# A change to a kernel

A Trainium2 kernel in Tile. Each change is traced through the code before it is run; then its result is given, and at the end why.

## The inputs

From the reference program:

~~~python
D_MODEL = 1024
BATCH = 1
SEQ = 1024
DEPTH = 1
MLA_HEADS = 8
MLA_Q_LORA = 256
MLA_KV_LORA = 128
MLA_NOPE_DIM = 64
MLA_ROPE_DIM = 32
MLA_V_DIM = 64
ROPE_THETA = 10000.0
Q_BLOCK = 128
SC_DIM = 256
SC_WIDTH = 3
SSD_HEADS = 4
SSD_HEAD_DIM = 64
SSD_GROUPS = 2
SSD_STATE = 128
SSD_CONV_WIDTH = 4
SSD_CHUNK = 128
FFN_DIM = 2816
FFN_CONV_WIDTH = 3
NORM_EPS = 1e-6
MLA_QK_DIM = MLA_NOPE_DIM + MLA_ROPE_DIM
MLA_OUT = MLA_HEADS * MLA_V_DIM
SSD_DIM = SSD_HEADS * SSD_HEAD_DIM
SSD_CONV_DIM = SSD_DIM + 2 * SSD_GROUPS * SSD_STATE
SSD_IN = SSD_DIM + SSD_CONV_DIM + SSD_HEADS
IN_WIDTHS = (MLA_Q_LORA, MLA_KV_LORA, MLA_ROPE_DIM, SC_DIM, SC_DIM, SC_DIM, SSD_IN)
IN_SPLITS = tuple(int(v) for v in np.cumsum(IN_WIDTHS)[:-1])
D_IN = sum(IN_WIDTHS)
D_MIX = MLA_OUT + SC_DIM + SSD_DIM
kernel_name = "hybrid_mla_shortconv_ssd_convffn"
~~~

The reference program's inputs, by name, type and shape:

~~~text
x: float32 [1, 1024, 1024]
positions: int32 [1, 1024]
norm_mix_pre: float32 [1, 1024]
norm_mix_post: float32 [1, 1024]
norm_ffn_pre: float32 [1, 1024]
norm_ffn_post: float32 [1, 1024]
w_in: float32 [1, 1024, 2212]
mla_q_norm: float32 [1, 256]
mla_w_q_up: float32 [1, 256, 768]
mla_kv_norm: float32 [1, 128]
mla_w_kv_up: float32 [1, 128, 1024]
sc_conv_w: float32 [1, 3, 256]
ssd_conv_w: float32 [1, 4, 768]
ssd_conv_b: float32 [1, 768]
ssd_dt_bias: float32 [1, 4]
ssd_a_log: float32 [1, 4]
ssd_d: float32 [1, 4]
ssd_norm: float32 [1, 256]
w_out: float32 [1, 1024, 1024]
ffn_w_up: float32 [1, 1024, 5632]
ffn_conv_w: float32 [1, 3, 5632]
ffn_conv_b: float32 [1, 5632]
ffn_w_down: float32 [1, 2816, 1024]
~~~

## The kernel

This version passes the check below. Parts that the changes do not touch are left out, as marked.

~~~python
import math
from contextlib import ExitStack
import concourse.bass as bass
import concourse.tile as tile
from concourse import mybir
from concourse._compat import with_exitstack
F32 = mybir.dt.float32
F32R = mybir.dt.float32r
BF16 = mybir.dt.bfloat16
I32 = mybir.dt.int32
AF = mybir.ActivationFunctionType
ALU = mybir.AluOpType
PSUM = bass.MemoryType.PSUM
DRAM = bass.MemoryType.DRAM
D = 1024
T = 1024
H = 8
# ... lines 18 to 21 left out
FFN = 2816
# ... lines 23 to 26 left out
NT = T // 128
NJ = FFN // 128
# ... lines 29 to 37 left out
def trunk(ctx: ExitStack, tc: tile.TileContext, x, xt, pos, cp, cst, amask, gains, wqkv, win, wqn, wqr, wkn,
          wv, wout, wup, wdn, out):
    nc = tc.nc
    pe, act, dve, pool, sp = nc.tensor, nc.scalar, nc.vector, nc.gpsimd, nc.sync
    def newpool(stack, name, bufs=1, **kw):
        if kw.get("space") is not DRAM:
            kw.setdefault("reuse_waits", "tile")
        return stack.enter_context(tc.tile_pool(name=name, bufs=bufs, **kw))
    const = newpool(ctx, "const")
    small = newpool(ctx, "small")
    wst = newpool(ctx, "wst")
# ... lines 49 to 61 left out
    def load_raw(src, w=1024):
        if more and more[2] % 3 == 2:
            raw = more[0].tile([128, 1024], F32, name="xraw")
        else:
            raw = wst.tile([128, 1024], F32, name="raw", bufs=2)
        if more:
            more[2] += 1
        sp.dma_start(out=raw[:, 0:w], in_=src)
        return raw
    more = []
    def split_w(raw, w=1024, eng=None):
        if more and more[1] % 4 == 3:
            hi = more[0].tile([128, 1024], F32R, name="xhi")
            lo = more[0].tile([128, 1024], F32R, name="xlo")
        else:
            hi = wst.tile([128, 1024], F32R, name="whi", bufs=3)
            lo = wst.tile([128, 1024], F32R, name="wlo", bufs=3)
# ... lines 79 to 81 left out
        (eng or pool).tensor_tensor(out=lo[:, 0:w], in0=raw[:, 0:w], in1=hi[:, 0:w].bitcast(F32), op=ALU.subtract)
        return hi, lo
    def load_w(src, w=1024):
        return split_w(load_raw(src, w), w)
    def mm3(ps, ah, al, bh, bl, start, stop):
        pe.matmul(ps, ah, bh, start=start, stop=False)
        pe.matmul(ps, ah, bl, start=False, stop=False)
        return pe.matmul(ps, al, bh, start=False, stop=stop)
    def rsqrt(sp_, v, n, tag, bufs=2):
# ... lines 91 to 102 left out
    def rsqrt_act(sp_, v, n, tag, bufs=2):
        y = sp_.tile([128, n], F32, name=tag + "_y", bufs=bufs)
        t = sp_.tile([128, n], F32, name=tag + "_t", bufs=bufs)
        act.activation(t, v, AF.Sqrt)
        dve.reciprocal(out=y, in_=t)
        dve.tensor_tensor(out=t, in0=y, in1=y, op=ALU.mult)
        dve.scalar_tensor_tensor(out=t, in0=t, scalar=-0.5, in1=v, op0=ALU.mult, op1=ALU.mult)
        dve.scalar_tensor_tensor(out=y, in0=t, scalar=1.5, in1=y, op0=ALU.add, op1=ALU.mult)
        return y
# ... lines 112 to 123 left out
    def bank(tag="sk"):
# ... lines 125 to 138 left out
    def mean_square(t):
        xk = st1.tile([128, D], F32, name="xk", bufs=4)
        junk = st1.tile([128, D], BF16, name="junk", bufs=1)
        sp.dma_start(out=xk, in_=x[t * 128:(t + 1) * 128, :])
        act.activation(junk, xk, AF.Square, accum_out=x_ss[:, t:t + 1])
# ... lines 144 to 163 left out
        act.activation(hs, ang, AF.Sin, scale=0.5)
# ... lines 165 to 167 left out
    with ExitStack() as g0:
        st = newpool(g0, "st0")
# ... lines 170 to 173 left out
        for _ in range(10):
# ... lines 175 to 218 left out
        sp.dma_start(out=dr, in_=sb)
        sp.dma_start(out=dst, in_=dr.rearrange("a b -> (a b)").partition_broadcast(dst.shape[0]))
    col_to_rows(rx, NT, small, rB, "rx")
    with ExitStack() as g2:
        st = newpool(g2, "st2")
# ... lines 224 to 229 left out
        sp.dma_start(out=rope_d, in_=tb)
        jk = st.tile([128, 256], BF16, name="jk")
# ... lines 232 to 235 left out
        v2 = st.tile([128, 2, NT], F32, name="v2")
# ... lines 237 to 251 left out
        for i in range(3):
            g = par("qn", i) if i < 2 else par("kvn")
            for hf in range(2):
# ... lines 255 to 260 left out
                dh, dl = qkvT[i][:, 0, ts], qkvT[i][:, 1, ts]
# ... lines 262 to 269 left out
        lo, hi = slice(0, 16), slice(16, 32)
        for a_, b_, op in ((lo, hi, ALU.subtract), (hi, lo, ALU.add)):
# ... lines 272 to 282 left out
        sp.dma_start(out=krope_d, in_=ks.bitcast(F32))
# ... lines 284 to 288 left out
    xp = newpool(a, "xp")
    xbc = [xp.tile([128, 2, T], F32, name=f"xbc{i}") for i in range(3)]
    marks = []
    def in_tile(src, after=None):
# ... lines 293 to 312 left out
    s_ = al.tile([128, 32], F32, name="s_")
    s2 = al.tile([128, 32], F32, name="s2")
# ... lines 315 to 342 left out
    sp.dma_start(out=acs_d.rearrange("c h l -> (c h) l"), in_=acr)
    for i in range(6):
        u = in_tile(win[i], last_sq if i == 2 else None)
        if i == 1:
            tc.add_manual_dep(first_tr.ins, marks[2].ins.name,
                              mybir.DependencyInfo(mybir.DependencyClass.NoSync, mybir.DependencyReason.DATA),
                              reason="the norms of c_q and c_kv take that long")
        acc = ut.tile([128, T], F32, name="acc", bufs=1)
        act.activation(acc, u, AF.Identity, scale=par("sdw", i * 4 + 3), bias=par("sdb", i))
# ... lines 352 to 356 left out
    with ExitStack() as g4:
        st = newpool(g4, "st4")
# ... lines 359 to 366 left out
        for hf in range(2):
            ts = slice(hf * 512, (hf + 1) * 512)
            pp = [bank(), bank()]
            for j in range(2):
                cs = slice(j * 128, (j + 1) * 128)
                for k in range(2):
                    mm3(pp[j], whv[:, k, cs], wlv[:, k, cs], qT[k][:, 0, ts], qT[k][:, 1, ts], k == 0, k == 1)
            for j in range(2):
                t1 = st.tile([128, 512], F32, name="t1", bufs=2)
                t2 = st.tile([128, 512], F32, name="t2", bufs=1)
# ... lines 377 to 381 left out
                dve.tensor_tensor(out=qr[:, 1, :], in0=t1, in1=qr[:, 0, :].bitcast(F32), op=ALU.subtract)
                sp.dma_start(out=qrope_d[j, :, :, ts], in_=qr.bitcast(F32))
    ss = ExitStack()
# ... lines 385 to 389 left out
    for c in range(NT):
        cs = slice(c * 128, (c + 1) * 128)
        aB = sd.tile([128, 4, 128], F32, name="aB", bufs=2)
        sp.dma_start(out=aB, in_=acs_d[c].rearrange("h l -> (h l)").partition_broadcast(128))
# ... lines 394 to 396 left out
        for h in range(4):
            dve.scalar_tensor_tensor(out=dg[:, h, :], in0=aB[:, h, :], scalar=acs[:, c * 4 + h:c * 4 + h + 1],
                                     in1=maskT, op0=ALU.subtract, op1=ALU.add)
        act.activation(dg, dg, AF.Exp)
        px = bank()
        for i in range(2):
            pe.transpose(px[:, i * 128:(i + 1) * 128], xs[:, i, cs], ident)
        for i in range(2):
            pe.transpose(px[:, 256 + i * 128:256 + (i + 1) * 128], Bm[:, i, cs], ident)
# ... lines 406 to 408 left out
        if c < NT - 1:
            bt = sd.tile([128, 256], F32, name="bt")
            act.copy(bt, px[:, 256:512])
            xe = sd.tile([128, 4, 64], F32, name="xe")
            dve.tensor_tensor(out=xe, in0=xd, in1=dg[:, :, 127:128].broadcast_to([128, 4, 64]), op=ALU.mult)
        psc = bank()
        for g in range(2):
            pe.matmul(psc[:, g * 128:(g + 1) * 128], Bm[:, g, cs], Cm[:, g, cs], start=True, stop=True)
        M = dg
        dve.tensor_tensor(out=M.rearrange("p (g r) l -> p g r l", g=2),
                          in0=psc[:, 0:256].rearrange("p (g l) -> p g l", g=2).unsqueeze(2).broadcast_to(
                              [128, 2, 2, 128]),
                          in1=dg.rearrange("p (g r) l -> p g r l", g=2), op=ALU.mult)
        if c > 0:
            Cd = sd.tile([128, 4, 128], F32, name="Cd")
            dve.tensor_tensor(out=Cd.rearrange("p (g r) l -> p g r l", g=2),
                              in0=Cm[:, :, cs].unsqueeze(2).broadcast_to([128, 2, 2, 128]),
                              in1=eB.rearrange("p (g r) l -> p g r l", g=2), op=ALU.mult)
        py = bank()
# ... lines 428 to 432 left out
        if c < NT - 1:
            pst = bank()
# ... lines 435 to 441 left out
            else:
                dve.tensor_tensor(out=new, in0=prev, in1=eB[:, :, 127:128].broadcast_to([128, 4, 64]), op=ALU.mult)
                dve.tensor_tensor(out=new, in0=new, in1=pv, op=ALU.add)
            prev = new
        for i in range(2):
            dve.scalar_tensor_tensor(out=yz[:, i, cs], in0=xs[:, i, cs], scalar=par("dsk", i),
                                     in1=py[:, i * 128:(i + 1) * 128], op0=ALU.mult, op1=ALU.add)
            dve.tensor_tensor(out=yz[:, i, cs], in0=yz[:, i, cs], in1=y[6 + i][:, cs], op=ALU.mult)
        sq = sd.tile([128, 2, 128], F32, name="sq")
        act.activation(sq, yz[:, :, cs], AF.Square)
        for i in range(2):
            pe.matmul(py[:, 256:258], sq[:, i, :], ones, start=i == 0, stop=i == 1)
        dve.tensor_scalar(out=vs[:, c:c + 1], in0=py[:, 256:257], scalar1=1.0 / 256, scalar2=EPS, op0=ALU.mult,
                          op1=ALU.add)
# ... lines 456 to 460 left out
    ss.close()
    for i in range(2):
# ... lines 463 to 465 left out
        acc = ut.tile([128, T], F32, name="acc", bufs=1)
        act.activation(acc, uc, AF.Copy, scale=par("scw", i * 3 + 2))
        taps(acc, uc, "scw", i, 3)
        ub = in_tile(win[10 + 3 * i])
        dve.tensor_tensor(out=y[4 + i], in0=acc, in1=ub, op=ALU.mult)
    a.close()
# ... lines 472 to 474 left out
    b = ExitStack()
    psb = newpool(b, "psb", bufs=2, space=PSUM)
    def sbank(tag):
        return psb.tile([128, 512], F32, name=tag, bufs={"po": 1, "pt": 3, "S": 4}[tag])
# ... lines 479 to 486 left out
    sp.dma_start(out=mstrip, in_=amask)
    for i in range(2):
        sp.dma_start(out=Kt[i][rope0[i]:rope0[i] + ROPE].bitcast(F32), in_=krope_d)
# ... lines 490 to 495 left out
    raw = load_raw(wv, 512)
    act.copy(wvb[0], raw[:, 0:512])
    pool.tensor_tensor(out=wvb[1], in0=raw[:, 0:512], in1=wvb[0].bitcast(F32), op=ALU.subtract)
    def values(q, V, g):
        t = 2 * g
        pv = sbank("pt")
        for u in range(2):
            ts = slice((t + u) * 128, (t + u + 1) * 128)
            ds = slice(q * 256, (q + 1) * 256)
# ... lines 505 to 507 left out
        act.copy(V[:, t:t + 2, :, 0:64], pvv)
        dve.tensor_tensor(out=V[:, t:t + 2, :, 64:128], in0=pvv, in1=V[:, t:t + 2, :, 0:64].bitcast(F32),
                          op=ALU.subtract)
# ... lines 511 to 516 left out
    def first_rows(K, hf, src):
        ts = slice(hf * 512, (hf + 1) * 512)
        act.copy(K[0:64, 0, ts], src[0:64, :])
        return dve.tensor_tensor(out=K[0:64, 1, ts], in0=src[0:64, :], in1=K[0:64, 0, ts].bitcast(F32),
                                 op=ALU.subtract)
    def project(pr):
        cs = slice(pr * 128, (pr + 1) * 128)
# ... lines 524 to 526 left out
        for hf in range(2):
            ts = slice(hf * 512, (hf + 1) * 512)
            pk = sbank("S")
            mm3(pk, wkh[:, cs], wkl[:, cs], kvT[:, 0, ts], kvT[:, 1, ts], True, True)
            if pr:
                act.copy(kst[:, ts], pk)
            else:
                first_rows(Kt[0], hf, pk)
                rest.append((kst, ts, pk))
        for hf in range(2):
            ts = slice(hf * 512, (hf + 1) * 512)
            pq_ = sbank("S")
            for k in range(2):
                mm3(pq_, wqh[:, k, cs], wql[:, k, cs], qT[k][:, 0, ts], qT[k][:, 1, ts], k == 0, k == 1)
            if pr:
                act.copy(qst[:, ts], pq_)
            else:
                last = first_rows(Qt[0], hf, pq_)
                rest.append((qst, ts, pq_))
        for dst, ts, ps in rest:
            (dve.tensor_copy if dst is qst else act.copy)(dst[64:128, ts], ps[64:128, :])
        stage[pr] = kst, qst
        return None if pr else last
    def prepare(h):
        pr, eo = divmod(h, 2)
        if eo == 0:
            last = project(pr)
        K, Q = Kt[eo], Qt[eo]
        rows = slice(eo * 64, eo * 64 + 64)
        for dst, src in ((K, stage[pr][0]), (Q, stage[pr][1])) if h else ():
            pool.tensor_copy(dst[rows, 0, :], src[rows, :])
            last = pool.tensor_tensor(out=dst[rows, 1, :], in0=src[rows, :], in1=dst[rows, 0, :].bitcast(F32),
                                      op=ALU.subtract)
        for j in range(2):
            r0 = rope0[eo] + 16 * j
            sp.dma_start(out=Q[r0:r0 + 16].bitcast(F32), in_=qrope_d[j, 16 * h:16 * (h + 1)])
        return last
    def a8(own):
        return own.tile([128, 4, 512], F32R, name="a8", bufs=3 if own is keep else 11)
    ysp = {}
    def split_y(tp, kh, own):
        ts = slice(tp * 256, (tp + 1) * 256)
        w_ = ysp[tp, kh] = a8(own)
        for k in range(4):
            act.copy(w_[:, k, 0:256], y[4 * kh + k][:, ts])
            dve.tensor_tensor(out=w_[:, k, 256:512], in0=y[4 * kh + k][:, ts], in1=w_[:, k, 0:256].bitcast(F32),
                              op=ALU.subtract)
    def scores(h, g):
# ... lines 575 to 578 left out
        for jj in range(2):
            j = 2 * g + jj
            n = (j + 1) * 128
            qs = slice(j * 128, (j + 1) * 128)
            p = wk_.tile([128, T], F32, name="P", bufs=7)
            first = n if n <= 512 else min(512, n - 256)
            for c, (c0, e_) in enumerate(((0, first), (first, n - first))[:1 + wide]):
                S = sbank("S")
                w = max(256, e_)
                last_score[0] = mm3(S[:, 0:w], Q[:, 0, qs], Q[:, 1, qs], K[:, 0, c0:c0 + w], K[:, 1, c0:c0 + w], True, True)
                dve.tensor_tensor_reduce(out=p[:, c0:c0 + e_], in0=S[:, 0:e_],
                                         in1=mstrip[:, T - n + c0:T - n + c0 + e_], scale=1.0, scalar=-3e38,
                                         op0=ALU.add, op1=ALU.max, accum_out=m[:, 2 * c + jj:2 * c + jj + 1])
            P.append(p)
# ... lines 593 to 596 left out
        for jj in range(2):
            j = 2 * g + jj
            n = (j + 1) * 128
            last_exp[0] = act.activation(P[jj][:, 0:n], P[jj][:, 0:n], AF.Exp, scale=SCALE, bias=m[:, jj:jj + 1],
                                         accum_out=lsum[:, h, j:j + 1])
        return P
    def transposed(P, g, kk):
        pt = sbank("pt")
        if kk == g:
# ... lines 606 to 610 left out
            sl = slice(128, 512)
            parts = ((2 * g, 256), (2 * g + 1, 0))
        else:
# ... lines 614 to 620 left out
            sl = slice(0, 512)
            parts = ((2 * kk, 0), (2 * kk + 1, 256))
        act.copy(pth[:, sl], pt[:, sl])
        dve.tensor_tensor(out=ptl[:, sl], in0=pt[:, sl], in1=pth[:, sl].bitcast(F32), op=ALU.subtract)
        return pth, ptl, parts
    def weighted(h, g, kk, V, pth, ptl, parts):
        last = orders[h == H - 1].index(g) % 2
        if not last and kk == 0:
            po[0] = sbank("po")
        o = po[0][:, (g % 2) * 256:(g % 2 + 1) * 256]
        for z, (kb, c0) in enumerate(parts):
            pe.matmul(o, V[:, kb, h % 4, :], pth[:, c0:c0 + 256], start=kk == 0 and z == 0, stop=False)
            pe.matmul(o, V[:, kb, h % 4, :], ptl[:, c0:c0 + 256], start=False, stop=kk == g and z == 1)
        if last and kk == g:
# ... lines 635 to 637 left out
            act.copy(tmp, po[0][64:128, :])
            dve.tensor_tensor(out=y[pr][eo * 64:eo * 64 + 64, G * 512:(G + 1) * 512], in0=po[0][0:64, :], in1=tmp,
                              op=ALU.add)
            if eo and G == (h < H - 1):
                normalise(pr)
    def normalise(pr):
        if pr == 3:
            raw = [load_raw(wout[k]) for k in (4, 5)]
            with tc.issue_after(prepared.ins):
                for k in (4, 5):
                    wk[k] = split_w(raw[k - 4])
# ... lines 649 to 657 left out
        rows_out[0] = sp.dma_start(out=ld.rearrange("a (j q) -> (a j) q", q=128), in_=lr)
        lB = wk_.tile([128, T], F32, name="lB")
        for eo in range(2):
            spread[0] = sp.dma_start(out=lB[eo * 64:(eo + 1) * 64, :], in_=ld[eo].partition_broadcast(64))
# ... lines 662 to 667 left out
    def drain(n):
        while len(queue) > n:
            weighted(*queue.pop(0))
    prepared = prepare(0)
    orders = (0, 1, 2, 3), (3, 2, 1, 0)
    steps = [(h, g) for h in range(H) for g in orders[h == H - 1]]
    ahead = [scores(*steps[i]) for i in range(1)]
    for i, (h, g) in enumerate(steps):
        if i % 4 == 0:
            if h % 4 == 0:
# ... lines 678 to 681 left out
                with tc.issue_after(last_score[0].ins):
# ... lines 683 to 686 left out
        if i + 1 < len(steps):
            ahead.append(scores(*steps[i + 1]))
        P = ahead.pop(0)
        for kk in range(g + 1):
            queue.append((h, g, kk, V, *transposed(P, g, kk)))
            drain(2)
    drain(0)
    b.close()
    ac = newpool(acts, "ac", bufs=11)
    more.extend((newpool(acts, "wx"), 2, 0))
    cpool = ExitStack()
    psc = newpool(cpool, "psc", space=PSUM)
    def cbank():
        return psc.tile([128, 512], F32, name="cb", bufs=6)
    x2_d = dram.tile([T, D], F32, name="x2_d")
    cw = ExitStack()
    split_y(1, 1, ac)
    split_y(3, 1, ac)
    with tc.issue_after(rows_out[0].ins), tc.issue_after(last_exp[0].ins):
        wk[6] = load_w(wout[6])
    with tc.issue_after(spread[0].ins):
# ... lines 708 to 710 left out
    ypool_s.close()
    rs_ = ExitStack()
# ... lines 713 to 715 left out
    gpost = cgp.tile([128, D], F32, name="gpost")
    sp.dma_start(out=gpost, in_=gains[0].partition_broadcast(128))
    cwk = newpool(cw, "cwk")
    gpre = cwk.tile([128, D], F32, name="gpre")
    sp.dma_start(out=gpre, in_=gains[1].partition_broadcast(128))
    ops = {"11": [a8(ac), a8(ac)], "21": [a8(ac), a8(ac)]}
    hrow = [None] * NT
    H0, H1 = slice(0, 512), slice(512, 1024)
    def put(nm, src, t):
        if nm not in ops:
            own = {"T2": (keep, keep), "22": (keep, ac)}.get(nm, (ac, ac))
            ops[nm] = [a8(o_) for o_ in own]
        ts = slice((t % 4) * 128, (t % 4 + 1) * 128)
        pt = psc.tile([128, 512], F32, name="tp", bufs=2)
        for q in range(4):
            pe.transpose(pt[:, q * 128:(q + 1) * 128], src[:, q * 128:(q + 1) * 128], ident)
        hA, hB = ops[nm]
        ptv = pt.rearrange("p (k t) -> p k t", k=4)
        act.copy(hA[:, :, ts], ptv)
        dve.tensor_tensor(out=hB[:, :, ts], in0=ptv, in1=hA[:, :, ts].bitcast(F32), op=ALU.subtract)
    def sum_put(nm, t, eng, late=False):
        h0, h1 = hrow[t - 4], hrow[t]
        if nm == "22":
            put(nm, h1[:, H1], t)
            return
        if nm == "T1":
            dst, a_, b_ = h1[:, H0], h1[:, H0], h0[:, H0]
        elif nm == "T2":
            dst, a_, b_ = h1[:, H0], h1[:, H1], h1[:, H0]
        elif nm == "T3":
            dst, a_, b_ = h0[:, H0], h1[:, H0], h0[:, H0]
        else:
            dst = cwk.tile([128, 512], F32, name="t4", bufs=2) if t < 6 else h0[:, H1]
            a_, b_ = h0[:, H1], h1[:, H0]
        eng.tensor_tensor(out=dst, in0=a_, in1=b_, op=ALU.subtract)
        if late:
            return dst
        put(nm, dst, t)
    korder = ((4, 5, 6, 7, 0, 1, 2, 3), (1, 2, 3, 0, 7, 6, 5, 4), (6, 5, 4, 7, 0, 1, 2, 3))
    def out_weights(g):
        r = {k: wk[k] for k in korder[g][:3 if g else 4]}
        for k in korder[g][len(r):]:
            r[k] = split_w(load_raw(wout[k]), eng=dve if k % 2 or not g else pool)
# ... lines 759 to 761 left out
    def out_products(g, grp, ws):
        po = [[cbank(), cbank()] for _ in grp]
        for ki, k in enumerate(korder[g]):
            wh, wl = ws[k]
            for i, t in enumerate(grp):
                w_ = ysp[t // 2, k // 4][:, k % 4, :]
                c0 = (t % 2) * 128
                for dh in range(2):
                    ds = slice(dh * 512, (dh + 1) * 512)
                    mm3(po[i][dh], w_[:, c0:c0 + 128], w_[:, 256 + c0:384 + c0], wh[:, ds], wl[:, ds], ki == 0, ki == 7)
        return po
    def load_x(grp):
        r = []
        for t in grp:
            for dh in range(2):
                xk = cxk.tile([128, 512], F32, name="xk", bufs=5)
                act.dma_start(out=xk, in_=x[t * 128:(t + 1) * 128, dh * 512:(dh + 1) * 512])
                r.append(xk)
        return r
    def norms(grp, po, xks):
        jk = cwk.tile([128, 512], BF16, name="jk2")
        n = len(grp)
        def mean(ss):
            v = cwk.tile([128, 3], F32, name="v1", bufs=2)
            dve.tensor_tensor(out=v[:, 0:n], in0=ss[:, 0:n, 0], in1=ss[:, 0:n, 1], op=ALU.add)
            dve.tensor_scalar(out=v[:, 0:n], in0=v[:, 0:n], scalar1=1.0 / D, scalar2=EPS, op0=ALU.mult, op1=ALU.add)
            return rsqrt_act(cwk, v[:, 0:n], n, f"rn{n}")
        ss1 = cwk.tile([128, 3, 2], F32, name="ss1", bufs=2)
        ss2 = cwk.tile([128, 3, 2], F32, name="ss2", bufs=2)
        for i, t in enumerate(grp):
            if t in (0, 4, 6, 7):
                m = cwk.tile([128, D], F32, name="mxa", bufs=2)
            elif t in (1, 5):
                m = cmr.tile([128, D], F32, name="mxb", bufs=2)
            else:
                m = cwk.tile([128, D], F32, name="mxc", bufs=2)
            hrow[t] = m
            for dh in range(2):
                ds = slice(dh * 512, (dh + 1) * 512)
                act.activation(jk, po[i][dh], AF.Square, accum_out=ss1[:, i, dh:dh + 1])
                dve.tensor_tensor(out=m[:, ds], in0=po[i][dh], in1=gpost[:, ds], op=ALU.mult)
        r1 = mean(ss1)
        for i, t in enumerate(grp):
            m = hrow[t]
            for dh in range(2):
                ds = slice(dh * 512, (dh + 1) * 512)
                dve.scalar_tensor_tensor(out=m[:, ds], in0=m[:, ds], scalar=r1[:, i:i + 1], in1=xks[2 * i + dh],
                                         op0=ALU.mult, op1=ALU.add)
                act.activation(jk, m[:, ds], AF.Square, accum_out=ss2[:, i, dh:dh + 1])
            act.dma_start(out=x2_d[t * 128:(t + 1) * 128, :], in_=m)
        r2 = mean(ss2)
        for c_ in (H0, H1):
            for i, t in enumerate(grp):
                m = hrow[t][:, c_]
                dve.scalar_tensor_tensor(out=m, in0=m, scalar=r2[:, i:i + 1], in1=gpre[:, c_], op0=ALU.mult,
                                         op1=ALU.mult)
                if t < 4:
                    put("11" if c_ is H0 else "21", m, t)
    grps = ((0, 1, 4), (5, 2, 3), (6, 7))
    with tc.issue_after(spread[0].ins), tc.issue_after(last_exp[0].ins):
        ws = out_weights(0)
    po = out_products(0, grps[0], ws)
    xks = load_x(grps[0])
    ws = out_weights(1)
    norms(grps[0], po, xks)
# ... lines 827 to 829 left out
    xks = load_x(grps[1])
# ... lines 831 to 834 left out
    norms(grps[1], po, xks)
# ... lines 836 to 841 left out
    xks = load_x(grps[2])
    g_d = dram.tile([NJ, 128, T], F32, name="g_d")
    NE = 3
    fr = ExitStack()
    def half(w, c):
        return [v_[:, c].rearrange("p (k c) -> p k c", k=4) for v_ in w]
    def first_weights(j, rg):
        ta = split_w(rg)
        return {"11": half(ta, H0), "12": half(ta, H1)}
    wts = [first_weights(j, load_raw(wup[j])) for j in range(NE)]
    norms(grps[2], po, xks)
    rs_.close()
    fa = newpool(fr, "fa", side="right")
    fb = newpool(fr, "fb", side="right")
    fu = newpool(fr, "fu", side="right")
    def sab_weights(w, rg, ru, eng):
        sab = fa.tile([128, 1024], F32, name="sab")
        eng.tensor_tensor(out=sab[:, H0], in0=ru[:, H0], in1=ru[:, H1], op=ALU.add)
        eng.tensor_tensor(out=sab[:, H1], in0=sab[:, H0], in1=rg[:, H0], op=ALU.subtract)
        tb = split_w(sab, eng=dve if w is wts[2] else pool)
        w.update({"S1": half(tb, H0), "S2": half(tb, H1)})
        return sab
    def scd_weights(w, rg, ru, sab=None):
        scd = fb.tile([128, 1024], F32, name="scd")
        if sab is None:
            dve.tensor_tensor(out=scd[:, H0], in0=ru[:, H0], in1=ru[:, H1], op=ALU.add)
            dve.tensor_tensor(out=scd[:, H1], in0=scd[:, H0], in1=rg[:, H0], op=ALU.subtract)
            sab = scd
        dve.tensor_tensor(out=scd[:, H0], in0=rg[:, H0], in1=ru[:, H0], op=ALU.subtract)
        dve.tensor_tensor(out=scd[:, H1], in0=rg[:, H1], in1=sab[:, H1], op=ALU.subtract)
        tc_ = split_w(scd, eng=dve if w is wts[2] else pool)
        dh_ = ft.tile([128, 512], F32R, name="a22h", bufs=2)
        dl_ = ft.tile([128, 512], F32R, name="a22l", bufs=2)
        act.copy(dh_, ru[:, H1])
        pool.tensor_tensor(out=dl_, in0=ru[:, H1], in1=dh_.bitcast(F32), op=ALU.subtract)
        w.update({"S3": half(tc_, H0), "S4": half(tc_, H1), "22": half((dh_, dl_), H0)})
    def product(ps, a_, b_, w, start, c=slice(0, 512)):
        wh, wl = w[a_]
        hA, hB = ops[b_]
        for k in range(4):
            for i, (l_, r_) in enumerate(((wh, hA), (wh, hB), (wl, hA))):
                pe.matmul(ps[:, c], l_[:, k, :], r_[:, k, c], start=start and k == 0 and i == 0,
                          stop=k == 3 and i == 2, skip_group_check=not start or c.stop - c.start < 512)
    def conv(dst, i, u):
        act.activation(dst, u, AF.Identity, scale=par("fcw", i * 3 + 2), bias=par("fcb", i))
        taps(dst, u, "fcw", i, 3)
    def pair_first(j, w, early):
        ug = fu.tile([128, T], F32, name="ug", bufs=3)
        b_ = cbank()
        product(b_, "11", "11", w, True)
        act.copy(ug[:, H0], b_)
        if not early:
            return ug, b_
        a_ = cbank()
        product(a_, "12", "21", w, True)
        dve.tensor_tensor(out=ug[:, H0], in0=a_, in1=ug[:, H0], op=ALU.add)
        return ug, b_
    def pair_s1(j, w, ug, b_, early):
        if j < NJ - 1:
            uu = ft.tile([128, T], F32, name="uu", bufs=3)
        else:
            uu = fu.tile([128, T], F32, name="ug", bufs=3)
        c_ = cbank()
        product(c_, "S1", "T1", w, True)
        act.copy(uu[:, H1], c_)
        if not early:
            pair_p2(w, ug)
        return c_, uu
    def pair_p2(w, ug):
        a_ = psc.tile([128, 512], F32, name="tp", bufs=2)
        product(a_, "12", "21", w, True)
        dve.tensor_tensor(out=ug[:, H0], in0=a_, in1=ug[:, H0], op=ALU.add)
    def pair_s2(j, w, ug, b_):
        product(b_, "S2", "T2", w, False)
        act.copy(ug[:, H1], b_)
    def pair_s3(w, b_, uu):
        product(b_, "S3", "T3", w, False)
        dve.tensor_tensor(out=uu[:, H1], in0=b_, in1=uu[:, H1], op=ALU.add)
    def pair_s4(j, w, ug, b_, c_, uu, s3=True):
        product(c_, "S4", "22", w, False)
        dve.tensor_tensor(out=ug[:, H1], in0=c_, in1=ug[:, H1], op=ALU.add)
        if s3:
# ... lines 924 to 932 stand in the diff
        act.activation(cg, cg, AF.Silu)
        conv(cu, NJ + j, uu)
        if j < NJ - 2:
            dve.tensor_tensor(out=uu, in0=cg, in1=cu, op=ALU.mult)
            sp.dma_start(out=g_d[j], in_=uu)
# ... lines 938 to 949 stand in the diff
    for j in range(NE):
        sab_weights(wts[j], *raws(j), pool if j < 2 else dve)
    for nm in ("T1", "T2", "22", "T3", "T4"):
        if nm == "T4":
            put("T4", t4, 4)
            put("T4", t5, 5)
        for t in (6, 7):
            sum_put(nm, t, dve)
    cb_ = []
    for c in (slice(0, 256), slice(256, 512)):
        if c.start:
            cw.close()
            fs = ExitStack()
            ft = newpool(fs, "ft")
        for j in range(NE):
            if c.start == 0:
                cb_.append(cbank())
            product(cb_[j], "S1", "T1", wts[j], c.start == 0, c)
        for j in range(NE):
            ug, b_ = fst[j]
            product(b_, "S2", "T2", wts[j], False, c)
            act.copy(ug[:, 512 + c.start:512 + c.stop], b_[:, c])
    cu_ = []
    for j in range(NE):
        uu = ft.tile([128, T], F32, name="uu", bufs=3)
        act.copy(uu[:, H1], cb_[j])
        cu_.append((cb_[j], uu))
    for j in range(NE):
        scd_weights(wts[j], *raws(j))
        pair_s4(j, wts[j], *fst[j], *cu_[j])
        if j:
            pair_end(j - 1, wts[j - 1], *fst[j - 1], *cu_[j - 1])
    def weights(j):
        rg, ru = raws(j)
# ... lines 984 to 1011 stand in the diff
        if j < NJ - 1:
            wts.append(weights(j + 1))
        if j == NJ - 1:
            cu_.append(pair_s1(j, wts[j], *fst[j], True))
            pair_s3(wts[j], fst[j][1], cu_[j][1])
        if j >= NE:
            pair_s4(j, wts[j], *fst[j], *cu_[j], j < NJ - 1)
        if j < NJ - 1:
# ... lines 1020 to 1188 stand in the diff
def _layout(i):
    import numpy as np
    f = np.float32
    L = {}
    x = np.asarray(i["x"])[0]
    L["x"] = x
    L["xt"] = x.T.reshape(KD, 128, T)
    L["pos"] = np.asarray(i["positions"])[0].reshape(NT, 128).T
    cp = np.zeros((128, NCP), f)
    def put(name, arr, at=0):
        c = _COLS[name] + at
        cp[:, c:c + arr.shape[1]] = arr
    def cols(v):
        return np.asarray(v).reshape(-1, 128).T
    put("gmix", cols(i["norm_mix_pre"][0]))
    for name, key, n, w in (("scw", "sc_conv_w", 2, 3), ("sdw", "ssd_conv_w", 6, 4), ("fcw", "ffn_conv_w", 44, 3)):
        put(name, np.asarray(i[key])[0].reshape(w, n, 128).transpose(2, 1, 0).reshape(128, n * w))
    put("sdb", cols(i["ssd_conv_b"][0]))
    put("fcb", cols(i["ffn_conv_b"][0]))
    put("qn", cols(i["mla_q_norm"][0]))
    put("kvn", cols(i["mla_kv_norm"][0]))
    put("sdn", cols(i["ssd_norm"][0]))
    put("dsk", cols(np.repeat(np.asarray(i["ssd_d"])[0], 64)))
    put("dtb", np.broadcast_to(np.asarray(i["ssd_dt_bias"])[0], (128, 4)))
    put("alog", np.broadcast_to(np.asarray(i["ssd_a_log"])[0], (128, 4)))
    inv = (1.0 / (10000.0 ** (np.arange(0, ROPE, 2, dtype=np.float64) / ROPE))).astype(f)
    put("invf", np.broadcast_to(inv, (128, 16)))
    L["cp"] = cp
    r = np.arange(128)
    low = r[:, None] > r[None, :]
    L["cst"] = np.concatenate([np.eye(128, dtype=f), np.where(low, 0.0, 1.0).astype(f),
                               np.where(low, NEG, 0.0).astype(f)], axis=1)
    L["amask"] = np.concatenate([np.zeros((128, T - 128), f), np.where(low.T, NEG, 0.0).astype(f)], axis=1)
    L["gains"] = np.stack([np.asarray(i[k])[0] for k in ("norm_mix_post", "norm_ffn_pre", "norm_ffn_post")])
    w = np.asarray(i["w_in"])[0]
    L["wqkv"] = np.concatenate([w[:, 0:416], w[:, 2208:2212]], axis=1).reshape(KD, 128, NQ)
    def ctile(m):
        k = m.shape[0] // 128
        return m.reshape(k, 128, m.shape[1]).transpose(1, 0, 2).reshape(128, k * m.shape[1])
    starts = [1440 + 128 * j for j in range(6)] + [1184, 1312]
    for j in range(2):
        starts += [672 + 128 * j, 928 + 128 * j, 416 + 128 * j]
    L["win"] = np.stack([ctile(w[:, s:s + 128]) for s in starts])
    wq = np.asarray(i["mla_w_q_up"])[0].reshape(256, H, QK)
    L["wqn"] = ctile(wq[:, :, :NOPE].reshape(256, 512))
    L["wqr"] = ctile(np.concatenate([wq[:, :, NOPE:NOPE + 16].reshape(256, 128),
                                     wq[:, :, NOPE + 16:].reshape(256, 128)], axis=1))
    wkv = np.asarray(i["mla_w_kv_up"])[0].reshape(128, H, NOPE + VD)
    L["wkn"] = wkv[:, :, :NOPE].reshape(128, 512)
    L["wv"] = wkv[:, :, NOPE:].reshape(128, 512)
    L["wout"] = np.asarray(i["w_out"])[0].reshape(8, 128, D)
    wu = np.asarray(i["ffn_w_up"])[0]
    L["wup"] = wu.reshape(KD, 128, 2 * NJ, 128).transpose(2, 1, 0, 3).reshape(2 * NJ, 128, 1024)
    L["wdn"] = np.asarray(i["ffn_w_down"])[0].reshape(NJ, 128, D)
    return {k: np.ascontiguousarray(L[k]) for k in _INS}
def kernel(**inputs):
# ... lines 1245 to 1250 left out
    o = nc.dram_tensor("out_0", (T, D), F32, kind="ExternalOutput").ap()
# ... lines 1252 to 1254 left out
    return r.results[0]["out_0"].reshape(1, T, D)
~~~

## The check

Each version is built for the chip and then run in the instruction-level simulator with its race detector on. The run must end, and the outputs must be finite and agree with the reference within bounds. A version can fail by a data race, a semaphore race, a deadlock, NaN or inf, wrong values, a read of memory that it has not written, or a refusal by the build. The simulator fills memory that was never written with NaN and refuses most reads of bytes that still belong to an earlier tile. Tile gives a tile its slot at its first write; tiles of one tag take their slots in the order in which the code first writes them, while other ready work may be reordered; a deadlock over slots is found when the kernel is built.

## Change 1, to the kernel above

~~~diff
--- before.py
+++ after.py
@@ -924,9 +924,9 @@
             pair_s3(w, b_, uu)
     def pair_end(j, w, ug, b_, c_, uu):
         product(b_, "22", "T4", w, False)
-        copied[0] = act.copy(uu[:, H0], b_)
         if j == NJ - 1:
             return
+        act.copy(uu[:, H0], b_)
         gate(j, ug, uu, ft.tile([128, T], F32, name="cg"), ft.tile([128, T], F32, name="cu"))
     def gate(j, ug, uu, cg, cu):
         conv(cg, j, ug)
@@ -938,12 +938,7 @@
         else:
             dve.tensor_tensor(out=ug, in0=cg, in1=cu, op=ALU.mult)
             late_g.append((j, ug))
-    copied = [None]
     late_g = []
-    def write_late(after):
-        j, g = late_g.pop(0)
-        with tc.issue_after(after.ins):
-            sp.dma_start(out=g_d[j], in_=g)
     def raws(j):
         return load_raw(wup[j]), load_raw(wup[NJ + j])
     fst = [pair_first(j, wts[j], True) for j in range(NE)]
@@ -984,28 +979,6 @@
         w = first_weights(j, rg)
         scd_weights(w, rg, ru, sab_weights(w, rg, ru, dve))
         return w
-    nst = 0
-    last_split = [None, None, None]
-    def operands(g, w):
-        nonlocal nst
-        if nst % 7 >= 3:
-            hi = dk.tile([128, 1024], F32R, name="oh", bufs=4)
-            lo = dk.tile([128, 1024], F32R, name="ol", bufs=4)
-        else:
-            hi = wst.tile([128, 1024], F32R, name="whi", bufs=3)
-            lo = wst.tile([128, 1024], F32R, name="wlo", bufs=3)
-        nst += 1
-        act.copy(hi[:, H0], g)
-        last_split[1] = dve.tensor_tensor(out=lo[:, H0], in0=g, in1=hi[:, H0].bitcast(F32), op=ALU.subtract)
-        last_split[0] = act.copy(hi[:, H1], w)
-        last_split[2] = pool.tensor_tensor(out=lo[:, H1], in0=w, in1=hi[:, H1].bitcast(F32), op=ALU.subtract)
-        return hi, lo
-    def queued(really=True):
-        stack = ExitStack()
-        if really:
-            for i_ in list(last_split):
-                stack.enter_context(tc.issue_after(i_.ins))
-        return stack
     for j in range(NE - 1, NJ):
         if j >= NE:
             pair_s2(j, wts[j], *fst[j])
@@ -1020,169 +993,230 @@
             fst.append(pair_first(j + 1, wts[j + 1], j == NJ - 2))
         if j < NJ - 2:
             cu_.append(pair_s1(j + 1, wts[j + 1], *fst[j + 1], False))
-        if j == NJ - 1:
-            ready = operands(load_raw(g_d[0])[:, H0], load_raw(wdn[0])[:, H0])
         pair_end(j, wts[j], *fst[j], *cu_[j])
-    last_pair = (NJ - 1, fst[-1][0], cu_[-1][1], fa.tile([128, T], F32, name="sab"), fb.tile([128, T], F32, name="scd"))
-    cpool.close()
+    last = (NJ - 1, fst[-1][0], cu_[-1][1])
+    cgs = [fa.tile([128, T], F32, name="sab"), fb.tile([128, T], F32, name="scd")]
+    b_last = fst[-1][1]
     fs.close()
+    by_hand = ExitStack()
+    by_hand.enter_context(tc.manual_schedule(engines={pe.engine, act.engine, dve.engine}))
+    SUB, ADD = ALU.subtract, ALU.add
+    def low(eng, lo, src, hi):
+        eng.tensor_tensor(out=lo, in0=src, in1=hi.bitcast(F32), op=ALU.subtract)
+    def ew(eng, dst, a_, b_, op):
+        eng.tensor_tensor(out=dst, in0=a_, in1=b_, op=op)
     acts.close()
     more.clear()
     ds_ = ExitStack()
-    psd = newpool(ds_, "psd", bufs=4, space=PSUM)
-    st_ = newpool(ds_, "st", bufs=4)
-    w2_ = newpool(ds_, "w2", bufs=4)
-    gw = newpool(ds_, "gw", bufs=4)
+    dka = newpool(ds_, "dka", bufs=2)
+    xp = {i: newpool(ds_, f"x{i}p", bufs=6) for i in (3, 4, 2, 1)}
     ab = newpool(ds_, "ab")
-    dk = newpool(ds_, "dk")
+    dkb = newpool(ds_, "dkb")
     acc = [ab.tile([128, D], F32, name=f"acc{t}") for t in range(NT)]
-    ssd_ = dk.tile([128, NT, 2], F32, name="ssd")
-    def tok(ps, t, o, start, stop, more_=False):
+    X = {}
+    def load_x(i, p_):
+        x_ = X[i, p_] = xp[i].tile([128, 1024], F32, name=f"x{i}")
+        r_, c_ = 2 * p_ + (i in (2, 4)), H1 if i > 2 else H0
+        sp.dma_start(out=x_[:, H0], in_=g_d[r_][:, c_])
+        return sp.dma_start(out=x_[:, H1], in_=wdn[r_][:, H0 if i < 3 else H1])
+    def store_late(ld_):
+        j, g = late_g.pop(0)
+        with tc.issue_after(ld_.ins):
+            sp.dma_start(out=g_d[j], in_=g)
+    nsplit = 0
+    def slot(extra=None):
+        nonlocal nsplit
+        if extra is not None:
+            return [xp[extra].tile([128, 1024], F32, name=f"x{extra}").bitcast(F32R) for _ in range(2)]
+        i = nsplit % 6
+        nsplit += 1
+        if i < 3:
+            return wst.tile([128, 1024], F32R, name="whi", bufs=3), wst.tile([128, 1024], F32R, name="wlo", bufs=3)
+        pl = dka if i < 5 else dkb
+        return pl.tile([128, 1024], F32R, name="oh"), pl.tile([128, 1024], F32R, name="ol")
+    def split(src, extra=None):
+        o = slot(extra)
+        act.copy(o[0], src)
+        low(dve, o[1], src, o[0])
+        return o
+    O = {}
+    def load_next(i, p_):
+        if p_ in chunks[0]:
+            load_x(i, p_ + n0)
+            if p_ == chunks[0][-1] and p_ + 1 + n0 in chunks[1]:
+                load_x(i, p_ + 1 + n0)
+    def s1t1(p_):
+        y_ = X["s", p_] = wst.tile([128, 1024], F32, name="raw", bufs=2)
+        ew(dve, y_[:, H0], X[3, p_][:, H0], X[4, p_][:, H0], ADD)
+        ew(dve, y_[:, H1], X[3, p_][:, H1], X[1, p_][:, H1], SUB)
+    def s3t3(p_):
+        ew(dve, X[3, p_][:, H0], X[1, p_][:, H0], X[3, p_][:, H0], SUB)
+        ew(dve, X[3, p_][:, H1], X[4, p_][:, H1], X[3, p_][:, H1], SUB)
+    def s2t2(p_):
+        ew(dve, X[1, p_][:, H0], X[4, p_][:, H0], X[3, p_][:, H0], SUB)
+        ew(dve, X[1, p_][:, H1], X[1, p_][:, H1], X[3, p_][:, H1], ADD)
+    def s4t4(p_):
+        ew(dve, X[2, p_], X[2, p_], X[1, p_], SUB)
+        load_next(1, p_)
+    SRC = {"P2": ((2, 0), (2, 0)), "P1": ((1, 0), (1, 0)), "P5": (("s", 1), ("s", 1)), "P6": ((1, 1), (1, 1)),
+           "P7": ((3, 1), (3, 1)), "P3": ((2, 1), (4, 0)), "P4": ((4, 0), (2, 1))}
+    SUMS = {"P5": s1t1, "P7": s3t3, "P6": s2t2, "P3": s4t4}
+    def tok(ps, t, ol, or_, start, stop, more_):
         ts = slice(t * 128, (t + 1) * 128)
-        hi, lo = o
-        for i, (l_, r_) in enumerate(((hi, hi), (hi, lo), (lo, hi))):
+        for i, (l_, r_) in enumerate(((ol[0], or_[0]), (ol[0], or_[1]), (ol[1], or_[0]))):
             pe.matmul(ps[t], l_[:, ts], r_[:, H1], start=start and i == 0, stop=stop and i == 2,
                       skip_group_check=more_)
+    chunks = (range(0, 5), range(5, 11))
+    steps = []
+    for ch in chunks:
+        steps += [("c", "P2", p_) for p_ in ch]
+        for p_ in ch:
+            steps += [("b", "P1", p_), ("c", "P5", p_)]
+        steps += [("b", q_, p_) for q_ in ("P6", "P7") for p_ in ch]
+        if ch is chunks[-1]:
+            steps += [("c", "P3", p_) for p_ in ch]
+        else:
+            for p_ in ch:
+                steps += [("c", "P3", p_), ("b", "P4", p_)]
+    at = {(q_, p_): k for k, (_, q_, p_) in enumerate(steps)}
+    n0 = len(chunks[0])
+    units = []
+    for k, (_, q_, p_) in enumerate(steps):
+        for s_ in SRC[q_]:
+            u_ = s_ + (p_,)
+            if u_ not in [v[0] for v in units]:
+                units.append((u_, k))
+    LEAD = 4
+    before = {}
+    def do(k, f, *a_):
+        before.setdefault(max(k, 0), []).append((f, a_))
+    for ci, ch in enumerate(chunks):
+        k0 = at["P2", ch[0]]
+        n = len(ch)
+        for i, p_ in enumerate(ch):
+            do(at["P1", p_] - LEAD - 1, s1t1, p_)
+            do(k0 + n - LEAD + 2 + 13 * i // 5, s3t3, p_)
+            do(k0 + n - LEAD + 2 + 13 * i // 5, s2t2, p_)
+            do(at["P7", ch[0]] + (i - 5 if ci else 2 * i - 1), s4t4, p_)
+    if True:
+        for i in (2, 1):
+            for p_ in chunks[0]:
+                ld_ = load_x(i, p_)
+        store_late(ld_)
+        for p_ in chunks[0]:
+            load_x(3, p_)
+            load_x(4, p_)
+    nu = 0
+    fin = None
+    xk = {}
+    def prepare_to(k):
+        nonlocal nu
+        while nu < len(units) and units[nu][1] <= k + (LEAD if units[nu][1] < at["P3", chunks[-1][0]] else 7):
+            (i, v, p_), k_ = units[nu]
+            extra = None
+            if k_ >= at["P3", chunks[-1][0]]:
+                m = nu - (len(units) - 12)
+                extra = 1 if m < 3 else 3 if m < 6 else None
+            O[i, v, p_] = split(X[i, p_], extra)
+            nu += 1
+            if (i, v) in ((2, 1), (3, 1), (4, 0)):
+                load_next(i, p_)
     def gather(ps, t, row, c, copy):
         dst = acc[row + t][:, c]
         if copy:
             act.copy(dst, ps[t])
         else:
-            dve.tensor_tensor(out=dst, in0=ps[t], in1=dst, op=ALU.add)
-    def squares(t, dh):
+            ew(dve, dst, ps[t], dst, ADD)
+    def squares(t, c):
         jk = fin.tile([128, 512], BF16, name="fjk")
-        act.activation(jk, acc[t][:, dh], AF.Square, accum_out=ssd_[:, t, dh is H1:(dh is H1) + 1])
-        pool.tensor_tensor(out=acc[t][:, dh], in0=acc[t][:, dh], in1=gfin[:, dh], op=ALU.mult)
+        act.activation(jk, acc[t][:, c], AF.Square, accum_out=ssd_[:, t, c is H1:(c is H1) + 1])
+    def gained(t, c):
+        ew(dve, acc[t][:, c], acc[t][:, c], gfin[:, c], ALU.mult)
     def load_x2(t):
-        xk = fin.tile([128, D], F32, name="fx", bufs=4)
-        sp.dma_start(out=xk, in_=x2_d[t * 128:(t + 1) * 128, :])
-        return xk
-    def final(ts, xks):
-        n = len(ts)
-        sl = slice(ts[0], ts[0] + n)
-        v = dk.tile([128, 4], F32, name="fv", bufs=2)[:, 0:n]
-        dve.tensor_tensor(out=v, in0=ssd_[:, sl, 0], in1=ssd_[:, sl, 1], op=ALU.add)
+        xk[t] = fin.tile([128, D], F32, name="fx", bufs=3)
+        sp.dma_start(out=xk[t], in_=x2_d[t * 128:(t + 1) * 128, :])
+    def scales(t, n=1):
+        v = fin.tile([128, 4], F32, name="fv", bufs=2)[:, 0:n]
+        ew(dve, v, ssd_[:, t:t + n, 0], ssd_[:, t:t + n, 1], ADD)
         dve.tensor_scalar(out=v, in0=v, scalar1=1.0 / D, scalar2=EPS, op0=ALU.mult, op1=ALU.add)
-        r = rsqrt_act(dk, v, n, f"fr{n}")
-        for i, t in enumerate(ts):
-            for c in (H1, H0):
-                if c is H1 and t in (4, 5):
-                    act.activation(acc[t][:, c], acc[t][:, c], AF.Copy, scale=r[:, i:i + 1])
-                    pool.tensor_tensor(out=acc[t][:, c], in0=acc[t][:, c], in1=xks[i][:, c], op=ALU.add)
-                else:
-                    dve.scalar_tensor_tensor(out=acc[t][:, c], in0=acc[t][:, c], scalar=r[:, i:i + 1],
-                                             in1=xks[i][:, c], op0=ALU.mult, op1=ALU.add)
-                (act if c is H0 else sp).dma_start(out=out[t * 128:(t + 1) * 128, c], in_=acc[t][:, c])
-    def run(ps, src, start, row, c, copy, ready=()):
-        n = len(src)
-        for i, gw in enumerate(src):
-            o = ready[i] if i < len(ready) else operands(*gw)
-            if i == 2 and len(ready) and copied:
-                tc.add_manual_dep(copied.pop().ins, last_split[0].ins.name,
-                                  mybir.DependencyInfo(mybir.DependencyClass.NoSync, mybir.DependencyReason.DATA),
-                                  reason="the first operands come before the end of the up projection")
-            for t in range(4):
-                tok(ps, t, o, start and i == 0, i == n - 1, not start)
-        if row is not None:
-            gathers(ps, row, c, copy)
-    def gathers(ps, row, c, copy):
+        return rsqrt_act(fin, v, n, f"fr{n}")
+    def finish(t, r, cs):
+        for c in cs:
+            dve.scalar_tensor_tensor(out=acc[t][:, c], in0=acc[t][:, c], scalar=r, in1=xk[t][:, c], op0=ALU.mult,
+                                     op1=ALU.add)
+            (act if c is H0 else sp).dma_start(out=out[t * 128:(t + 1) * 128, c], in_=acc[t][:, c])
+    prepare_to(-2)
+    act.copy(last[2][:, H0], b_last)
+    cpool.close()
+    psb_ = newpool(ds_, "psb", bufs=4, space=PSUM)
+    psc_ = newpool(ds_, "psc", bufs=4, space=PSUM)
+    bank = {}
+    for k, (bk_, q_, p_) in enumerate(steps):
+        ci = p_ >= n0
+        ch = chunks[ci]
+        for f, a_ in before.get(k, ()):
+            f(*a_)
+        prepare_to(k)
+        first = (p_ == ch[0]) and q_ in ("P2", "P1", "P5")
+        if first:
+            pool_ = psb_ if bk_ == "b" else psc_
+            bank[bk_] = [pool_.tile([128, 512], F32, name="p" + bk_) for _ in range(4)]
+        ps = bank[bk_]
+        stop = p_ == ch[-1]
+        (i, v), (i2, v2) = SRC[q_]
         for t in range(4):
-            gather(ps, t, row, c, copy)
-    def ew(eng, dst, a_, b_, op):
-        eng.tensor_tensor(out=dst, in0=a_, in1=b_, op=op)
-    def load_pairs(ch):
-        g1, w1, g2, w2 = {}, {}, {}, {}
-        for p_ in ch:
-            for r_, nm in ((g1, "g1"), (g2, "g2"), (w1, "w1"), (w2, "w2")):
-                r_[p_] = (w2_ if nm == "w2" else gw).tile([128, 1024], F32, name=nm)
-        for p_ in ch:
-            sp.dma_start(out=g1[p_], in_=g_d[2 * p_])
-            ld_ = sp.dma_start(out=w1[p_], in_=wdn[2 * p_])
-        if late_g:
-            write_late(ld_)
-        for p_ in ch:
-            sp.dma_start(out=g2[p_], in_=g_d[2 * p_ + 1])
-            ld_ = sp.dma_start(out=w2[p_], in_=wdn[2 * p_ + 1])
-        return g1, w1, g2, w2, ld_
-    def four(tag):
-        return [psd.tile([128, 512], F32, name=tag) for _ in range(4)]
-    SUB, ADD = ALU.subtract, ALU.add
-    chunks = (range(0, 3), range(3, 7), range(7, 11))
-    nxt = load_pairs(chunks[0])
-    for ci, ch in enumerate(chunks):
-        g1, w1, g2, w2, ld_ = nxt
-        first, last = ci == 0, ci == len(chunks) - 1
-        b_ = four("pb")
-        run(b_, [(g1[p_][:, H0], w1[p_][:, H0]) for p_ in ch], True, 0, H0, first,
-            [ready] if first else ())
-        for p_ in ch:
-            ew(pool, g1[p_][:, H1], g1[p_][:, H0], g1[p_][:, H1], SUB)
-            ew(dve, w1[p_][:, H1], w2[p_][:, H1], w1[p_][:, H1], SUB)
-        run(four("pc"), [(g2[p_][:, H0], w2[p_][:, H0]) for p_ in ch], True, 0, H0, False)
-        if last:
-            sp.dma_start(out=gfin, in_=gains[2].partition_broadcast(128))
-            for t in range(4):
-                squares(t, H0)
-        c_ = four("pc")
-        s2, t2 = {}, {}
-        for p_ in ch:
-            s2[p_] = st_.tile([128, 512], F32, name="s2")
-            t2[p_] = st_.tile([128, 512], F32, name="t2")
-            with queued(first and p_ == ch[0]):
-                ew(dve, s2[p_], g2[p_][:, H1], g1[p_][:, H1], SUB)
-                ew(dve, t2[p_], w1[p_][:, H1], w1[p_][:, H0], ADD)
-                o6 = operands(s2[p_], t2[p_])
-            ew(dve, g1[p_][:, H0], s2[p_], g1[p_][:, H0], ADD)
-            ew(dve, w1[p_][:, H0], w2[p_][:, H1], t2[p_], SUB)
-            o5 = operands(g1[p_][:, H0], w1[p_][:, H0])
-            for ps, o in ((b_, o6), (c_, o5))[::-1 if p_ == ch[-1] else 1]:
+            tok(ps, t, O[i, v, p_], O[i2, v2, p_], first, stop, q_ not in ("P2", "P1", "P5"))
+        if stop:
+            for row, c in {"P2": ((0, H0),), "P1": ((0, H0),), "P6": ((0, H1),), "P5": ((4, H1),), "P7": ((4, H1),),
+                           "P3": ((0, H1),), "P4": ((4, H0),)}[q_]:
                 for t in range(4):
-                    tok(ps, t, o, ps is c_ and p_ == ch[0], p_ == ch[-1], ps is b_)
-        for t in range(4):
-            gather(c_, t, 4, H1, first)
-        for t in range(4):
-            gather(b_, t, 0, H1, first)
-        src = []
-        for p_ in ch:
-            with queued():
-                ew(dve, g2[p_][:, H0], g2[p_][:, H0], s2[p_], SUB)
-            src.append((g2[p_][:, H0], w2[p_][:, H1]))
-        run(c_, src, False, 0, H1, False)
-        if last:
-            xks = [load_x2(t) for t in range(4)]
-            for t in range(4):
-                squares(t, H1)
-        run(b_, [(g1[p_][:, H1], w1[p_][:, H1]) for p_ in ch], False, 4, H1, False)
-        if first:
-            with queued():
-                gate(*last_pair)
-            write_late(ld_)
+                    gather(ps, t, row, c, not ci and q_ in ("P2", "P6", "P5", "P4"))
+        if not ci and q_ == "P7" and p_ == ch[0]:
+            gate(*last, *cgs)
+            ld_ = sp.dma_start(out=g_d[NJ - 1], in_=late_g.pop(0)[1])
             fr.close()
             fin = newpool(ds_, "fin")
             gfin = fin.tile([128, D], F32, name="gfin")
-        src = []
+            sp.dma_start(out=gfin, in_=gains[2].partition_broadcast(128))
+            ssd_ = fin.tile([128, NT, 2], F32, name="ssd")
+        if ci:
+            n = len(ch)
+            if q_ == "P6" and p_ == ch[0]:
+                for t in range(4):
+                    squares(t, H0)
+            if q_ == "P6" and p_ in ch[1:5]:
+                gained(p_ - ch[1], H0)
+            if q_ == "P3" and p_ == ch[0]:
+                for t in range(4):
+                    squares(4 + t, H1)
+                for t in range(3):
+                    load_x2(t)
+            if q_ == "P3" and p_ in ch[1:5]:
+                gained(4 + p_ - ch[1], H1)
+    ps = bank["b"]
+    for t in range(4):
+        squares(t, H1)
+    ch = chunks[-1]
+    for t in range(4):
         for p_ in ch:
-            with queued():
-                ew(dve, w2[p_][:, H0], w2[p_][:, H0], t2[p_], SUB)
-            src.append((g2[p_][:, H1], w2[p_][:, H0]))
-        if not last:
-            nxt = load_pairs(chunks[ci + 1])
-            run(b_, src, False, 4, H0, first)
-            continue
-        held = [operands(*s) for s in src]
-        final(range(4), xks)
-        xks = [load_x2(t) for t in range(4, 8)]
-        for t in range(4):
-            squares(4 + t, H1)
-        for t in range(4):
-            for i, o in enumerate(held):
-                tok(b_, t, o, False, i == len(held) - 1, True)
-            gather(b_, t, 4, H0, False)
-            squares(4 + t, H0)
-            if t == 1:
-                final([4, 5], xks[0:2])
-            elif t > 1:
-                final([4 + t], [xks[t]])
+            tok(ps, t, O[4, 0, p_], O[2, 1, p_], False, p_ == ch[-1], True)
+        if t == 0:
+            r = scales(0, 4)
+            for u in range(4):
+                gained(u, H1)
+                finish(u, r[:, u:u + 1], (H0, H1))
+                if u < 1:
+                    load_x2(3)
+            for u in (4, 5):
+                load_x2(u)
+        gather(ps, t, 4, H0, False)
+        squares(4 + t, H0)
+        gained(4 + t, H0)
+        r = scales(4 + t)
+        finish(4 + t, r, (H1, H0))
+        if t < 2:
+            load_x2(6 + t)
+    by_hand.close()
     ds_.close()
 _INS = ("x", "xt", "pos", "cp", "cst", "amask", "gains", "wqkv", "win", "wqn", "wqr", "wkn", "wv", "wout",
         "wup", "wdn")
~~~

### Trace

**1. Hunks in order.**
- `pair_end` returns before `act.copy(uu[:, H0], b_)` for `j == NJ - 1`. `copied`, `write_late`, `operands` and `queued` go.
- The early `ready` operands go.
- The down projection is rewritten. PE, ACT and DVE are hand ordered. Pools are `dka` (2), `x1`..`x4` (6 each), `ab`, `dkb` (1), PSUM `psb`/`psc` (4+4), and `fin` later.
- Chunks are pairs 0-4 and 5-10, with a `steps` list, a `units` list and `before` callbacks.
- The tail (squares, gains, scales, stores) is rewritten.

**2. Moved copy.** Who fills the last `uu[:, H0]`? `act.copy(last[2][:, H0], b_last)` does, before `cpool.close()` and before `gate(*last, *cgs)` at step 20. `last[2]` is an `fu` tile (`"ug"`, bufs 3), so `fs.close()` does not free it. `b_last` is the bank that the last P4-like product wrote, and no later `cbank()` takes it.

**3. Algebra.** `load_x` gives X1=[A11|B11], X2=[A12|B21], X3=[A21|B12], X4=[A22|B22].
- `s1t1`: A21+A22, B12-B11.
- `s3t3`: A11-A21, B22-B12.
- `s2t2`: A22-S3 = S2; B11+T3 = T2.
- `s4t4`: A12-S2, B21-T2 = -T4.

Bank c gives P2 to (0,H0), then afresh P5 to (4,H1), then P5+P3 to (0,H1). Bank b gives P1 to (0,H0), P1+P6 to (0,H1), +P7 to (4,H1), then -P4 to (4,H0). These are the four correct blocks. The copying set P2, P6, P5, P4 is the first touch of each quarter in chunk 0, and every other gather adds.

**4. Steps by hand.** Chunk 0: P2 0-4, P1 5+2i, P5 6+2i, P6 15-19, P7 20-24, P3 25+2i, P4 26+2i. Chunk 1: P2 35-40, P1 41+2i, P5 42+2i, P6 53-58, P7 59-64, P3 65-70. There are 77 units, and for k<25 and 35≤k≤64 the unit number equals the step.

**5. Are sources overwritten before they are split?**
- Chunk 0: X1 is split at 1+2i (1,3,5,7,9); `s2t2` runs at 3,5,8,10,13. `s1t1` at 0,2,4,6,8 precedes `s3t3` at 3,5,8,10,13.
- S2 is split at 11+i, after 13 at i=4 (15). S3 is split at 16+i. `s4t4` at 19+2i precedes its split at 21+2i.
- Chunk 1: `s1t1` 36+2i; X1 split 37+2i; `s3t3`/`s2t2` 39,41,44,46,49,52; S2 split 49+i (54 for i=5); `s4t4` 54-59; S4 split from 60.

Each value is read before its overwrite and made before its use.

**6. `raw`, two slots.** The third `s1t1` is at step 4, while the first one's split is at step 2. Chunk 1 keeps the same distance (40 against 38).

**7. Operand ring of six.** Middle: unit 31 (P3, pair 3) is split at 27 and takes unit 25's slot, last read at 26. Unit 33 at 29 takes 27's, last read at 28. Unit 39 at 35 takes 33's, last read at 34. End: unit 64 is split at 60, and 65-70 follow in the same call, on `x1` and `x3` slots. Six `x1` tiles take those of X1 5-10, last read by `s4t4` at 54-59. Six `x3` tiles take those of X3, whose last reader is unit 64's split, just before. Units 71, 72 at step 61 take slots of 59 and 60.

Units 73, 74 at step 62 take 61's and 62's. Unit 62 is read by the matmuls of step 62, which the code writes after this split. Likewise units 75, 76 at 63 wait for PE steps 63 and 64. Is that a cycle? Those matmuls need O62-O64, split by step 60, and bank b, whose last gather was at step 58. Nothing they need is behind the waiting ACT copy. PE is another queue, so the wait ends. It would become a cycle only if the builder ordered the three engines jointly.

**8. Input slots and DRAM rows.** Five of six `x1` slots are filled first; `load_x(1,5)` takes the free one, and `load_x(1,6)` takes pair 0's tile, finished by `s4t4(0)`. X2, X3, X4 reload after their last splits. Row 20 is stored by `store_late` before the first read of it (`load_x(3,10)`, step 20). Row 21 is stored at step 20 after `gate`; its first readers are `load_x(2,10)` and `load_x(4,10)` at step 29. `late_g` holds 20 and then 21, so both pops take the right one.

**9. PSUM.** `pc` is reallocated at 6, 35 and 42, after gathers at 4, 33 and 40. `pb` is reallocated at 41, after the gather at 34. `start` is true only on the first matmul of a fresh bank, and each tile has its own bank, so no group clears another's bits. Continued groups find their bits set, and gathers only read.

**10. Tail.** Squares of (0-3,H0) come at 53, after P1's gather at 51; (4-7,H1) at 65, after 64; (0-3,H1) after 70. `gained` follows each square. All twelve held operands have slots: six extra and six in the ring. `fx`, bufs 3: x2 tiles 0,1,2; 3 after `finish(0)`; 4 and 5 after `finish(3)`; 6 after `finish(4)`; 7 after `finish(5)`. Each load precedes its reader and follows the release it needs. `scales(4 + t)` returns a whole `[128, 1]` tile as the scalar, a legal per-partition operand in SBUF.

**11. Space.** Per partition: x pools 24×4096 = 98304; `acc` 32768; `dka` 16384; `dkb` 8192; `wst` 8×4096 = 32768. Sum 188416. With `fa`, `fb`, `fu` (20480): 208896 bytes, 204 KiB. After `fr.close()`, `fin` needs 12288+4096+1024 and small pieces, about 17 KiB, below the 20 KiB released. The usable size is about 208 KiB, leaving about 3,900 bytes for `const` and `small`. `cst` has 384 columns (1536 bytes) and `cp` about 251 (1004 bytes), 2540 in all. The rest is in lines left out. Small columns such as `x_ss` are 32 bytes each. It is tight, but nothing printed exceeds it. The `keep` tiles (24 KiB) could not have stood beside the old version's roughly 197 KiB either, so they are gone by then.

**12. Names.** `bank`, `xp`, `load_x`, `acc`, `xk` are rebound only after their older users have run. `SRC` keys with `"s"` reach `X["s", p_]`, written by `s1t1`. `nu` and `nsplit` exist before their closures run.

**13. Weighing.** No certain fault was found. The riskiest access is the split of units 74-76 into slots still awaiting later-written matmuls; it is closed by those matmuls needing only units already split. The remaining risks are the 4 KiB space margin and the rules of `manual_schedule`. The forecast is a pass.

Verdict before the run: it passes the check (chance of passing: 75 in 100).

### Result

The version passed the check.

## Why change 1 passed

A near version deadlocked:

~~~text
DeadlockException: Deadlock detected!
Tile fx_9776 (needed by I-9777, InstDMACopy from kernel.py::1139) is waiting for a slot of tag 'fx' (without tag= or offset=, a tile's tag is its name) of pool 'fin' (bufs=3); all of that tag's slots are held by fx_9661, fx_9663, fx_9665.
Tile raw_9083 (needed by I-9084, InstTensorTensor from kernel.py::1007) is waiting for a slot of tag 'raw' (without tag= or offset=, a tile's tag is its name) of pool 'wst' (bufs=2); all of that tag's slots are held by raw_8965, raw_9022.
[cut]
~~~

From that version to this one (the hunks that bear on the fault; 4 others are left out):

~~~diff
--- before.py
+++ after.py
@@ -1064,15 +1070,12 @@
     steps = []
     for ch in chunks:
-        ps_ = list(ch)
-        a0, z0 = ps_[0], ps_[-1]
-        steps += [("c", "P2", p_) for p_ in ps_] + [("b", "P1", p_) for p_ in ps_]
-        for p_ in ps_:
-            two = [("c", "P5", p_), ("b", "P6", p_)]
-            steps += two[::-1] if p_ == z0 else two
-        steps += [("b", "P7", p_) for p_ in ps_]
+        steps += [("c", "P2", p_) for p_ in ch]
+        for p_ in ch:
+            steps += [("b", "P1", p_), ("c", "P5", p_)]
+        steps += [("b", q_, p_) for q_ in ("P6", "P7") for p_ in ch]
         if ch is chunks[-1]:
-            steps += [("c", "P3", p_) for p_ in ps_]
+            steps += [("c", "P3", p_) for p_ in ch]
         else:
-            for p_ in ps_:
+            for p_ in ch:
                 steps += [("c", "P3", p_), ("b", "P4", p_)]
     at = {(q_, p_): k for k, (_, q_, p_) in enumerate(steps)}
@@ -1091,10 +1095,8 @@
         n = len(ch)
         for i, p_ in enumerate(ch):
-            lead = k0 + 3 * i + (2 if ci == 0 else -4)
-            do(lead, s1t1, p_)
-            do(lead + 1, s3t3, p_)
-            do(max(lead + 2, at["P1", p_] - 3), s2t2, p_)
-            do(at["P7", ch[0]] + (i if ci else 2 * i) - 1, s4t4, p_)
-    LEAD = 4
+            do(at["P1", p_] - LEAD - 1, s1t1, p_)
+            do(k0 + n - LEAD + 2 + 13 * i // 5, s3t3, p_)
+            do(k0 + n - LEAD + 2 + 13 * i // 5, s2t2, p_)
+            do(at["P7", ch[0]] + (i - 5 if ci else 2 * i - 1), s4t4, p_)
     if True:
         for i in (2, 1):
~~~

The point that broke in the near version is the `raw` tag: `s1t1` takes `wst.tile([128, 1024], F32, name="raw", bufs=2)`, and `split` must read that tile before the third one is written. DVE is listed in `tc.manual_schedule`, so a waiting write holds back every DVE instruction written after it.

In the near version the second chunk had `lead = k0 + 3 * i + (2 if ci == 0 else -4)`, with k0 = 35. This put `s1t1` at 31, 34 and 37. Its step order put the first P5 at 47, so with LEAD 4 the first split came at 43. The third `raw` write waited on a tile whose DVE reader stood later in the same order. The message shows that state: `raw_9083` waits while `raw_8965` and `raw_9022` hold both slots. These are likely pairs 7, 5 and 6. The `fx` wait is likely downstream, since the finishing DVE work sits behind the stuck write.

Now P1 and P5 alternate, and `do(at["P1", p_] - LEAD - 1, s1t1, p_)` ties each sum to its use. In the second chunk `s1t1` runs at 36+2i and its split at 38+2i. The third write, at 40, follows the first split, at 38. The two-slot limit comes from the code, and the slot wait from the message.

The trace in hindsight. The forecast was right. Step 6 decided it: third write at 4 against split at 2, and 40 against 38, both recounted and correct. The pass settles step 7's doubt about units 74 to 76, whose slots wait for matmuls written later: that cycle does not form in this build. It also settles, for the build, step 11's margin, which rested on left-out `const` and `small` contents. Step 11's remark on the `keep` tiles was inference. Step 13 ranked the operand ring as riskiest, while the near run shows that `raw` was the tag that broke. Nothing here was run on a chip.

To carry over. When a hand-ordered schedule moves a step or its lead, recount for each small tag, chunk by chunk, that the last reader of tile n stands before the first write of tile n+bufs on the same engine. A lead that works in the first chunk can fail in the second.
